# A change to a kernel

A Trainium2 kernel in Tile. Each change is traced through the code before it is run; then its result is given, and at the end why.

## The inputs

From the reference program:

~~~python
D_MODEL = 1024
BATCH = 1
SEQ = 256
DEPTH = 2
ATT_HEADS = 4
ATT_DIM = 64
ATT_QK = ATT_HEADS * 2 * ATT_DIM
ATT_WIDTH = ATT_HEADS * 2 * ATT_DIM
ROT_DIM = ATT_DIM // 4
ROPE_THETA = 500000.0
Q_BLOCK = 128
GDN_HEADS = 4
GDN_DK = 128
GDN_DV = 128
GDN_WIDTH = GDN_HEADS * GDN_DV
GDN_CONV_CH = 2 * GDN_HEADS * GDN_DK + GDN_WIDTH
CONV_K = 4
GDN_CHUNK = 64
IN_COLS = 2 * ATT_QK + ATT_WIDTH + GDN_CONV_CH + GDN_WIDTH + 2 * GDN_HEADS + 2 * D_MODEL
D_FF = 2816
N_EXPERTS = 8
TOP_K = 2
D_EXPERT = 3584
MOE_BLOCK = 256
NORM_EPS = 1e-6
MAX_POS_OFFSET = 4096
kernel_name = 'hybrid_diffattn_gdn_moe_block'
~~~

The reference program's inputs, by name, type and shape:

~~~text
x: float32 [1, 256, 1024]
positions: int32 [1, 256]
norm_mix_w: float32 [2, 1024]
w_in: float32 [2, 1024, 5640]
q_norm_w: float32 [2, 64]
k_norm_w: float32 [2, 64]
lam_vec: float32 [2, 4, 64]
subln_w: float32 [2, 128]
conv_w: float32 [2, 4, 1536]
a_log: float32 [2, 4]
dt_bias: float32 [2, 4]
gdn_norm_w: float32 [2, 128]
w_branch_a: float32 [2, 512, 1024]
w_branch_b: float32 [2, 512, 1024]
w_out: float32 [2, 1024, 1024]
norm_ffn_w: float32 [2, 1024]
ffn_w_gate_up: float32 [1, 1024, 5632]
ffn_w_down: float32 [1, 2816, 1024]
router_w: float32 [1, 1024, 8]
router_b: float32 [1, 8]
moe_w_gate_up: float32 [1, 8, 1024, 7168]
moe_w_down: float32 [1, 8, 3584, 1024]
~~~

## The kernel

This version passes the check below. Parts that the changes do not touch are left out, as marked.

~~~python
import math
from contextlib import ExitStack
import numpy as np
import concourse.bass as bass
import concourse.bacc as bacc
import concourse.tile as tile
from concourse import mybir
from concourse.bass_utils import run_bass_kernel_spmd
F32 = mybir.dt.float32
F32R = mybir.dt.float32r
I32 = mybir.dt.int32
AF = mybir.ActivationFunctionType
ALU = mybir.AluOpType
AX = mybir.AxisListType
P = 128
S = 256
NB = S // P
D = 1024
KD = D // P
# ... lines 20 to 31 left out
D_EXP = 3584
# ... lines 33 to 36 left out
K_TRI, K_IOTA, K_JLT, K_ROPE, K_TOK, K_KEPT = 0, 256, 384, 448, 456, 460
# ... lines 38 to 41 left out
HALF = P // 2
def few(q):
    return RANKS[q] >= 5
def shape_constants():
# ... lines 46 to 54 left out
    c[:, K_TOK:K_TOK + 4] = np.arange(P)[:, None] + np.array([0, P, S, 0])
    c[:, K_POS:K_POS + 8] = RANKS
    c[:, K_POS + 8:K_POS + 16] = [HALF if few(i) else P for i in range(N_EXP)]
# ... lines 58 to 61 left out
    for i, b in enumerate(LEVELS):
# ... lines 63 to 65 left out
class Even:
    def __init__(self, pool, small):
        self.pool, self.small = pool, small
    def tile(self, shape, dtype, past=0, **kw):
        n = math.prod(shape[1:])
        if past:
            return self.pool.tile([shape[0], n + 128], dtype, **kw)[:, past:past + n].rearrange("p (a b) -> p a b", a=shape[1])
        return (self.small if n % 64 else self.pool).tile(shape, dtype, **kw)
def build(ctx, tc, nc, A, out, upto=99):
    whp = hp = None
    PSUM = bass.MemoryType.PSUM
    cp = Even(ctx.enter_context(tc.tile_pool(name="cp", bufs=1)), ctx.enter_context(tc.tile_pool(name="cs", bufs=1)))
    rawp = ctx.enter_context(tc.tile_pool(name="rawp", bufs=NRAW))
    cb = ctx.enter_context(tc.tile_pool(name="cb", bufs=1))
    V, T, G, SC = nc.vector, nc.tensor, nc.gpsimd, nc.scalar
    x = cp.tile([P, NB, D], F32, name="x")
# ... lines 82 to 85 left out
    K = cp.tile([P, K_KEPT], F32, name="K")
    tri = K[:, K_TRI:K_TRI + 256]
    ones = K[:, K_TRI + 128:K_TRI + 256]
# ... lines 89 to 94 left out
    def psb(shape, name):
        return pp.tile(shape, F32, tag="b", bufs=3, name=name)
    def psc(shape, name, which=None):
        if which is None:
# ... lines 99 to 103 left out
    posi = cp.tile([P, NB], I32, name="posi")
    row = cp.tile([P, R_LV], F32, name="row")
    def late_constants():
        nc.sync.dma_start(K, A["consts"][:, 0:K_KEPT])
# ... lines 108 to 123 left out
    def split(raw_ap, shape, name):
        h = whp.tile(shape, F32R, tag="wh", name=f"wh_{name}")
        lo = whp.tile(shape, F32R, tag="wl", name=f"wl_{name}")
        n = shape[1] // pieces[0]
        for i in range(pieces[0]):
            q = slice(i * n, (i + 1) * n)
            SC.copy(h[:, q], raw_ap[:, q])
            V.tensor_tensor(lo[:, q], raw_ap[:, q], h[:, q], op=ALU.subtract)
        return h, lo
    def block(tag, name, shape=(P, UNIT), dtype=F32):
        return cb.tile(list(shape), dtype, tag=tag, name=name)
    ring, nraw, halves = [None] * NRAW, [0], [2]
    def load(src):
# ... lines 137 to 139 left out
        if tag is None:
            raw = rawp.tile([P, UNIT], F32, tag="raw", name=name)
# ... lines 142 to 148 left out
    class Parts:
# ... lines 150 to 154 left out
        def __init__(self, pool, l):
            self.pool, self.turns = pool, {}
            self.blocks = {f"c{i}": block(f"c{i}", f"blk{l}{i}") for i in range(8)}
        def tile(self, shape, dtype, name, tag=None, **kw):
            tag = tag or name
            if tag not in self.PLACES:
                return self.pool.tile(shape, dtype, name=name, tag=tag, **kw)
            i = self.turns.get(tag, 0)
            self.turns[tag] = i + 1
            where, o = self.PLACES[tag][i % len(self.PLACES[tag])]
            v = self.blocks[where][0:shape[0], o:o + math.prod(shape[1:])]
            dims = "abcd"[:len(shape) - 1]
            return v.rearrange(f"p ({' '.join(dims)}) -> p {' '.join(dims)}", **dict(zip(dims, shape[1:])))
    def weight_cols(w, u0, nk, name):
        subs = []
        for u in range(nk // 4):
            raw = load(w[u0 + u]).rearrange("p (k n) -> p k n", k=4)
            for s in range(2):
                h, lo = split(raw[:, 2 * s:2 * s + 2, :], [P, 2, 512], f"{name}_{u}_{s}")
                subs.append((4 * u + 2 * s, h, lo))
        return subs
    def weight_rows(w, u, name):
        raw = load(w[u]).rearrange("p (k n) -> p k n", k=2)
        return [split(raw[:, s, :], [P, D], f"{name}_{s}") for s in range(2)]
    class Stream:
# ... lines 180 to 183 left out
        def load_to(self, n):
            while len(self.raws) < min(n, len(self.units)):
                c, u = self.units[len(self.raws)]
                self.raws.append(load(c["w"][c["u0"] + u]).rearrange("p (k n) -> p k n", k=4))
        def split_to(self, n):
            while len(self.subs) < min(n, 2 * len(self.units)):
# ... lines 190 to 193 left out
                self.subs.append(split(raw, [P, 2, 512], f"{c['name']}_{u}_{i % 2}"))
        def run(self, done, now):
            i = 0
            for c in self.chunks:
                while c["need"] is not None and (c["need"] not in done or now[0] < done[c["need"]]):
# ... lines 199 to 201 left out
                if c["held"]:
# ... lines 203 to 213 left out
                for s in range(0 if c["held"] else nk // 2):
# ... lines 215 to 217 left out
                    for t in range(4):
                        if tok:
# ... lines 220 to 222 left out
                            first, last = k == 0, k == nk - 1
                            mm(o, ah[:, k, bs], wh[:, t // 2, :], first, False)
                            mm(o, ah[:, k, bs], wl[:, t // 2, :], False, False)
                            mm(o, al[:, k, bs], wh[:, t // 2, :], False, last)
                        else:
                            o = ps[t // 2][:, t % 2, :]
                            q = slice(t * P, (t + 1) * P)
                            for kk in range(2):
                                k = 2 * s + kk
                                first, last = k == 0, k == nk - 1
                                mm(o, wh[:, kk, q], ah[:, k, :], first and t % 2 == 0, False)
# ... lines 234 to 238 left out
    def interleave(chains, stream):
# ... lines 240 to 242 left out
        while live or fill is not None:
            for st in live:
                if st[2] is not None and st[2] in done:
                    st[1], st[2] = done[st[2]], None
                if st[2] is None and st[1] <= now[0]:
                    try:
                        r = next(st[0])
                    except StopIteration:
                        live.remove(st)
                        break
                    if isinstance(r, str):
                        st[2] = r
                    else:
                        now[0] += r[0]
                        st[1] = now[0] + r[1]
                    break
            else:
                if fill is not None:
                    try:
                        r = next(fill)
# ... lines 263 to 265 left out
                    now[0] += 0.2 if r is None else r
                else:
                    now[0] += 0.2
    def mm(o, lhsT, rhs, start, stop):
        T.matmul(o, lhsT, rhs, start=start, stop=stop)
    def wstat(subs, act, nt, ps, nk):
        ah, al = act
        for k0, wh, wl in subs:
            for t in range(nt):
                o = ps[t // 2][:, t % 2, :]
                cs_ = slice(t * P, (t + 1) * P)
                for kk in range(2):
                    k = k0 + kk
                    first, last = k == 0, k == nk - 1
                    mm(o, wh[:, kk, cs_], ah[:, k, :], first and t % 2 == 0, False)
# ... lines 281 to 284 left out
        V.tensor_scalar(a, src, scale, eps, op0=ALU.mult, op1=ALU.add)
# ... lines 286 to 293 left out
    def norm_scale(pool, tag, bufs):
# ... lines 295 to 301 left out
        V.scalar_tensor_tensor(a, ss[:, :, 0], D * EPS, ss[:, :, 1], op0=ALU.add, op1=ALU.add)
# ... lines 303 to 305 left out
    def turn_x(kp):
        ps = psb([P, 2, S], "pnt")
# ... lines 308 to 312 left out
    def turned(pool, w, name, past=0):
        if past:
            both = pool.tile([P, 2 * KD, S], F32R, past=past, tag="hh", name=f"hh_{name}")
            hh, hl = both[:, 0:KD, :], both[:, KD:2 * KD, :]
# ... lines 317 to 319 left out
        for kp in range(KD // 2):
# ... lines 321 to 324 left out
            for i in range(2):
                k = 2 * kp + i
                V.scalar_tensor_tensor(hl[:, k, :], ps[:, i, :], w[:, k:k + 1], hh[:, k, :], op0=ALU.mult, op1=ALU.subtract)
        return hh, hl
    def scales(pool):
        r = norm_scale(pool, "cs", 2)
        rc = pool.tile([P, NB], F32, name="rc")
        V.tensor_scalar(rc, r, math.sqrt(D), None, op0=ALU.mult)
# ... lines 333 to 346 left out
    def attention_constants(mp):
# ... lines 348 to 353 left out
        V.tensor_reduce(ls, lp.rearrange("p l a d -> p (l a) d"), axis=AX.X, op=ALU.add)
        SC.activation(ls, ls, AF.Exp)
        lsv = ls.rearrange("p (l a) -> p l a", a=2)
        V.tensor_tensor(nlam, lsv[:, :, 1], lsv[:, :, 0], op=ALU.subtract)
        for l in range(DEPTH):
            lam_init = 0.8 - 0.6 * math.exp(-0.3 * l)
            V.tensor_scalar(nlam[:, l:l + 1], nlam[:, l:l + 1], lam_init, None, op0=ALU.subtract)
        posf = cp.tile([P, NB], F32, name="posf")
        V.tensor_copy(posf, posi)
        inv = K[:, K_ROPE:K_ROPE + 8]
# ... lines 364 to 367 left out
        c1 = 6.28125
        c2 = float(np.float32(np.round((TWO_PI - c1) * 2.0 ** 21) / 2.0 ** 21))
        c3 = float(np.float32(TWO_PI - c1 - c2))
        MAGIC = 12582912.0
        for i, (off, add) in enumerate(((0.25, math.pi / 2), (0.0, 0.0))):
            n = cp.tile([P, NB, 8], F32, name=f"n{i}")
            V.tensor_scalar(n, ang, 1.0 / TWO_PI, off, op0=ALU.mult, op1=ALU.add)
            V.tensor_scalar(n, n, MAGIC, None, op0=ALU.add)
            V.tensor_scalar(n, n, MAGIC, None, op0=ALU.subtract)
# ... lines 377 to 384 left out
    def mixer(l, mp):
# ... lines 386 to 409 left out
        def conv(c, dst):
            def evict(ps):
                for i in range(2):
                    acc = mp.tile([P, 2, S], F32, tag="cv", bufs=2, name="cacc")
                    src = mp.tile([P, 2, S], F32, tag="cs", bufs=2, name="csrc")
                    V.tensor_tensor(src, ps[i], rB, op=ALU.mult)
                    for j in range(2):
                        t = 4 * c + 2 * i + j
                        SC.activation(acc[:, j, :], src[:, j, :], AF.Copy, scale=cw[:, 3, t:t + 1])
                        for sh in range(1, 4):
                            V.scalar_tensor_tensor(acc[:, j, sh:], src[:, j, :S - sh], cw[:, 3 - sh, t:t + 1],
                                                   acc[:, j, sh:], op0=ALU.mult, op1=ALU.add)
                    d = dst[:, 2 * i:2 * i + 2, :]
                    SC.activation(d, acc, AF.Tanh)
                    V.scalar_tensor_tensor(d, d, 1.0, acc, op0=ALU.add, op1=ALU.mult)
            return evict
        def square_sums(src, name):
            sq = mp.tile([P, HEADS, S], F32, tag="t4", bufs=2, name=f"sq{name}")
            SC.activation(sq, src, AF.Square)
            ps = psb([P, NB, HEADS], f"pss{name}")
# ... lines 430 to 433 left out
        def head_norm(b, po, bank, extra, name):
# ... lines 435 to 438 left out
            V.tensor_reduce(ss, sq, axis=AX.X, op=ALU.add)
            if extra is None:
# ... lines 441 to 444 left out
            on = mp.tile([P, HEADS, P], F32, name="on", **tmp)
            V.tensor_tensor(on, po, r[:, :, None].to_broadcast([P, HEADS, P]), op=ALU.mult)
            def turn():
# ... lines 448 to 451 left out
            return turn
        def gdn_pre(done, now):
            w8s = mp.tile([P, KD, 16], F32R, name="w8s")
            SC.copy(w8s[:, :, 0:8], w8)
            V.tensor_tensor(w8s[:, :, 8:16], w8, w8s[:, :, 0:8], op=ALU.subtract)
            pb = psb([16, S], "pb")
# ... lines 458 to 463 left out
            pb2 = psb([P, NB, 16], "pb2")
# ... lines 465 to 481 left out
            V.tensor_scalar(w1, w1, 1.0, None, op0=ALU.subtract)
# ... lines 483 to 493 left out
            pgc = psb([P, NB, HEADS], "pgc")
# ... lines 495 to 499 left out
            for hh in range(2):
                pr = psb([P, 2, S], "pr")
# ... lines 502 to 505 left out
                for i in range(2):
                    h = 2 * hh + i
                    V.scalar_tensor_tensor(E0[:, h, :], pr[:, i, :], gc[:, 0, h:h + 1], M[:, K_MUP:K_MUP + 256],
                                           op0=ALU.subtract, op1=ALU.add)
                    V.scalar_tensor_tensor(E1[:, h, :], pr[:, i, P:S], gc[:, 1, h:h + 1], M[:, K_MUP:K_MUP + 128],
                                           op0=ALU.subtract, op1=ALU.add)
# ... lines 512 to 521 left out
            for h in range(HEADS):
                pk = psb([P, S + P], "pk")
# ... lines 524 to 530 left out
        def solve(b):
            def chain(done, now):
# ... lines 533 to 541 left out
                V.tensor_tensor(Sb, idb, Nb, op=ALU.subtract)
                V.transpose(Tb.rearrange("p h c -> p (h c)"), Sb.rearrange("p h c -> p (h c)"))
                for i in range(1, len(LEVELS)):
                    Nb = level(i)
                    yield 0.85, 2.0
                    pX = psb([P, HEADS, P], "pX")
# ... lines 548 to 552 left out
                    pT = psb([P, HEADS, P], "pT")
                    for h in range(HEADS):
                        mm(pT[:, h, :], Si[:, b, h, :], X[:, h, :], True, True)
                    V.tensor_tensor(Tb, Tb, pT, op=ALU.subtract)
                    V.transpose(Sb.rearrange("p h c -> p (h c)"), Tb.rearrange("p h c -> p (h c)"))
                yield 0.43, 2.0
                pX = psb([P, HEADS, 32], "pX")
                X = mp.tile([P, HEADS, P], F32, tag=f"X{b}", name="X")
                pT = psb([P, HEADS, 32], "pT")
                pairs = [(slice(q, q + 32), slice(q + 32, q + 64)) for q in (0, 64)]
                for a, c in pairs:
# ... lines 564 to 567 left out
                for a, c in pairs:
# ... lines 569 to 574 left out
                pX = psb([P, HEADS, 64], "pX")
# ... lines 576 to 580 left out
                pS = psb([P, HEADS, 64], "pS")
# ... lines 582 to 587 left out
        def gdn_qk(done, now):
# ... lines 589 to 592 left out
            for h in range(HEADS):
                pq = psb([P, S + P], "pq")
# ... lines 595 to 600 left out
        def gdn_post(done, now):
            yield "cv"
            for b in range(NB):
                pv = psb([P, HEADS, P], "pv")
# ... lines 605 to 610 left out
            pU = psb([P, HEADS, P], "pU")
# ... lines 612 to 616 left out
            pR = psb([P, HEADS, P], "pR")
# ... lines 618 to 620 left out
            V.tensor_tensor(R, vm[:, 1, :, :], pR, op=ALU.subtract)
            yield 0.85, 1.3
            yield "A"
            po0 = psb([P, HEADS, P], "po0")
            for h in range(HEADS):
                mm(po0[:, h, :], E0[:, h, 0:P], vn[:, 0, h, :], True, True)
            turn0 = head_norm(0, po0, psb, qe, "b")
            yield 0.85, 0.0
            yield "S1"
            pU2 = psb([P, HEADS, P], "pU2")
# ... lines 631 to 634 left out
            po1 = psb([P, HEADS, P], "po1")
# ... lines 636 to 638 left out
            turn1 = head_norm(1, po1, psb, qe, "b")
# ... lines 640 to 644 left out
            for b, turn in enumerate((turn0, turn1)):
                pt_ = turn()
# ... lines 647 to 650 left out
                V.tensor_tensor(obl[:, :, bs], u, obh[:, :, bs], op=ALU.subtract)
# ... lines 652 to 656 left out
        def qk_evict(m):
            def evict(ps):
                rs = mp.tile([P, NB, 8], F32, tag="rs", bufs=2, name="rs")
                for b in range(NB):
# ... lines 661 to 664 left out
                    V.tensor_reduce(rs[:, b, :], sq, axis=AX.X, op=ALU.add)
# ... lines 666 to 674 left out
        def attention(done, now):
            yield "ak"
            for b in range(NB):
# ... lines 678 to 687 left out
                V.tensor_tensor(x1, rc, rb_, op=ALU.subtract)
# ... lines 689 to 699 left out
            def scores(h):
                pr_ = mp.tile([P, 2, S + P], F32, tag="pr_", bufs=2, name="pr_")
                st = mp.tile([P, 2, 2, NB], F32, tag="st", bufs=3, name="st")
# ... lines 703 to 709 left out
                V.tensor_reduce(st[:, 0, :, 0], pr_[:, :, 0:P], axis=AX.X, op=ALU.max)
                V.tensor_reduce(st[:, 0, :, 1], pr_[:, :, P:P + S], axis=AX.X, op=ALU.max)
                V.tensor_scalar(st[:, 0], st[:, 0], -0.125, None, op0=ALU.mult)
                for m in range(2):
                    for b in range(NB):
                        q = slice(0, P) if b == 0 else slice(P, P + S)
                        SC.activation(pr_[:, m, q], pr_[:, m, q], AF.Exp, bias=st[:, 0, m, b:b + 1], scale=0.125,
                                      accum_out=st[:, 1, m, b:b + 1])
                V.reciprocal(st[:, 1], st[:, 1])
                V.tensor_scalar(st[:, 1, 1, :], st[:, 1, 1, :], nlam[:, l:l + 1], None, op0=ALU.mult)
                for b in range(NB):
                    q = slice(0, P) if b == 0 else slice(P, P + S)
                    SC.activation(pr_[:, 1, q], pr_[:, 1, q], AF.Copy, scale=st[:, 1, 1, b:b + 1])
                    V.scalar_tensor_tensor(pr_[:, 0, q], pr_[:, 0, q], st[:, 1, 0, b:b + 1], pr_[:, 1, q],
                                           op0=ALU.mult, op1=ALU.add)
                return pr_
            def turn(h, pr_):
# ... lines 727 to 733 left out
            for h in range(HEADS):
                yield 1.3, 3.0
                nxt = scores(h + 1) if h + 1 < HEADS else None
                if nxt is not None:
# ... lines 738 to 740 left out
                turn(h, pr)
# ... lines 742 to 745 left out
            turns = []
            for b in range(NB):
# ... lines 748 to 752 left out
                turns.append(head_norm(b, po[b], psc, None, "a"))
# ... lines 754 to 756 left out
            for b in range(NB):
                pt_ = turns[b]()
                bs = slice(b * P, (b + 1) * P)
                SC.activation(oa[:, 0, :, bs], pt_, AF.Copy, scale=subw[:, l:l + 1])
                V.scalar_tensor_tensor(oa[:, 1, :, bs], pt_, subw[:, l:l + 1], oa[:, 0, :, bs], op0=ALU.mult, op1=ALU.subtract)
# ... lines 762 to 771 left out
        sg = {}
        def gate_evict(g, c):
            def evict(ps):
                tag, bufs = ((("t4", 2), ("kT", 1)), (("t4", 2), ("qT", 1)))[g][c]
                t = sg[g, c] = mp.tile([P, HEADS, S], F32, tag=tag, bufs=bufs, name=f"sg{g}{c}")
# ... lines 777 to 782 left out
        def yb_evict(c):
            def evict(ps):
                t = sg[1, c]
# ... lines 786 to 789 left out
        def ya_evict(c):
            def evict(ps):
# ... lines 792 to 794 left out
                ga, gb_, mh, ml = sg[0, c], sg[1, c], mg["h"], mg["l"]
                for i in range(2):
# ... lines 797 to 801 left out
                    V.scalar_tensor_tensor(ml[:, q2, :], ga[:, q, :], 0.5, mh[:, q2, :], op0=ALU.mult, op1=ALU.subtract)
# ... lines 803 to 809 left out
        def chunk(name, w, u0, nk, a, tok, evict, lat, need=None, held=False):
            return dict(name=name, w=w, u0=u0, nk=nk, act=a, tok=tok, evict=evict, lat=lat, need=need, held=held)
        class Late:
            def __init__(self, d, *keys):
                self.d, self.keys = d, keys
            def __iter__(self):
                v = self.d[self.keys[0]] if len(self.keys) == 1 else [self.d[k] for k in self.keys]
                return iter(v)
        wa, wb, wo = A["w_branch_a"][l], A["w_branch_b"][l], A["w_out"][l]
        stream = Stream([
# ... lines 820 to 835 left out
            chunk("wo1", wo, 2, KD, Late(mg, "h", "l"), True, out_evict(1), 0.0, held=True),
# ... lines 837 to 846 left out
    def ffn(l, fp):
# ... lines 848 to 851 left out
        po = [[psb([P, 512], f"pd{b}{n}") if (b, n) != (1, 1) else psc([P, 512], "pd11", 0) for n in range(2)]
# ... lines 853 to 858 left out
        def down(c, ah, al):
            w2 = weight_rows(wd, c, f"fd{c}")
            steps = [(s, n, b) for s in range(2) for n in range(2) for b in range(NB)]
            if 2 * c + 1 == nff - 1:
                steps.sort(key=lambda t: t[1:])
            for s, n, b in steps:
                wh, wl = w2[s]
                first, last = c + s == 0, 2 * c + s == nff - 1
                bs, ns = slice(b * P, (b + 1) * P), slice(512 * n, 512 * (n + 1))
                mm(po[b][n], ah[:, s, bs], wh[:, ns], first, False)
# ... lines 869 to 871 left out
        for c in range(nff // 2):
            pg, pu = [bank(f"pf{i}") for i in range(2)]
            wstat(weight_cols(wg, 2 * c, KD, f"fg{c}"), act, 4, [pg, pu], KD)
            gt = fp.tile([P, 2, S], F32, tag="gt", bufs=2, name="gt")
            up = fp.tile([P, 2, S], F32, tag="up", bufs=2, name="up")
            V.tensor_tensor(gt, pg, rB, op=ALU.mult)
            SC.activation(gt, gt, AF.Silu)
            V.tensor_tensor(up, pu, rB, op=ALU.mult)
            V.tensor_tensor(gt, gt, up, op=ALU.mult)
            ah = fp.tile([P, 2, S], F32R, tag="ah", bufs=3, name="ah")
            al = fp.tile([P, 2, S], F32R, tag="al", bufs=3, name="al")
            SC.copy(ah, gt)
            V.tensor_tensor(al, gt, ah, op=ALU.subtract)
            if pend:
                down(*pend)
            pend = (c, ah, al)
        down(*pend)
        with tc.high_priority():
            for n in range(2):
# ... lines 891 to 897 stand in the diff
            return tc.keep_in_program_order(ins)
        class Weights:
            def __init__(self, srcs, name):
                self.srcs, self.name = srcs, name
                self.raws, self.his, self.los = [], [], []
            def hi(self, n, first=None):
                while len(self.his) < min(n, len(self.srcs)):
                    i = len(self.his)
                    raw = load(source(*self.srcs[i]))
                    if first:
                        h = block(first, f"wh_{self.name}{i}", dtype=F32R)
                        SC.copy(h, raw)
                    else:
                        h = wp.tile([P, UNIT], F32R, tag="wh", bufs=4, name=f"wh_{self.name}{i}")
                        pin(SC.copy(h, raw))
                    self.raws.append(raw)
                    self.his.append(h)
            def lo(self, n):
                while len(self.los) < min(n, len(self.srcs)):
                    i = len(self.los)
                    self.hi(i + 1)
                    raw, h = self.raws[i], self.his[i]
                    if i % 3 == 0:
                        w = block("c7", f"wl_{self.name}{i}", dtype=F32R)
                    else:
                        w = wp.tile([P, UNIT], F32R, tag="wl", bufs=2, name=f"wl_{self.name}{i}")
                    pin(V.tensor_tensor(w, raw, h, op=ALU.subtract))
                    self.los.append(w)
            def take(self, i):
                self.hi(i + 4)
                self.lo(i + 3)
                return self.his[i], self.los[i]
        who = ep.tile([P, E], I32, name="who")
        number = [0] + [None] * (E - 1)
        def source(name, q, u):
            if number[q] is None:
                number[q] = nc.values_load(who[0:1, q:q + 1], engines=[mybir.EngineType.SP], min_val=0, max_val=E - 1)
            return A[name][number[q], u]
        def sources(order):
            srcs, prev = [], []
            for q, c in order:
# ... lines 939 to 947 stand in the diff
            nc.scalar.dma_start(wn, A["norm_moe"].partition_broadcast(P))
            V.tensor_scalar(wn, wn, math.sqrt(D), None, op0=ALU.mult)
            rw = ep.tile([P, KD, E], F32, name="rw")
            nc.scalar.dma_start(rw, A["router_w"].rearrange("p (k n) -> p k n", k=KD))
            wc = cols[:, V_FFN + 8 * l:V_FFN + 8 * l + 8]
            V.scalar_tensor_tensor(rw, rw, math.sqrt(D), wc[:, :, None].to_broadcast([P, KD, E]), op0=ALU.mult, op1=ALU.mult)
            hT = ep.tile([P, KD, S], F32, tag="hTe", bufs=2, name="hTr")
            xs = [ep.tile([P, D], F32, tag=("xs0", "hTf")[b], name=f"xs{b}") for b in range(NB)]
            pl = [psc([P, E], f"pl{b}", b) for b in range(NB)]
            ss = ep.tile([P, NB, 2], F32, name="nss")
            a = ep.tile([P, NB], F32, name="nra")
            r = ep.tile([P, NB], F32, name="nr")
            work = wp.tile([P, UNIT], F32, tag="wl", bufs=2, name="work")
            gt, eq = (work[:, i * NB * E * E:(i + 1) * NB * E * E].rearrange("p (b e j) -> p b e j", b=NB, e=E) for i in range(2))
            rank, lg, ex = (work[:, 2 * NB * E * E + i * NB * E:2 * NB * E * E + (i + 1) * NB * E].rearrange("p (b e) -> p b e", b=NB)
# ... lines 963 to 969 stand in the diff
            slot = ep.tile([P, NB, E], F32, name="slot")
            def scores(b, n):
                ns = slice(512 * n, 512 * (n + 1))
                ps = psb([P, 4, P], "pnt")
                for i in range(4):
                    T.transpose(ps[:, i, :], x[:, b, (4 * n + i) * P:(4 * n + i + 1) * P], ident)
                SC.copy(hT[:, 4 * n:4 * n + 4, b * P:(b + 1) * P], ps)
                sq = ep.tile([P, 512], F32, tag="eah", bufs=1, name="nsq")
                SC.activation(sq, x[:, b, ns], AF.Square, accum_out=ss[:, b, n:n + 1])
                for k in range(4 * n, 4 * n + 4):
                    mm(pl[b], hT[:, k, b * P:(b + 1) * P], rw[:, k, :], k == 0, k == KD - 1)
            def choose(b):
                c = slice(b, b + 1)
                V.scalar_tensor_tensor(a[:, c], ss[:, b, 0:1], D * EPS, ss[:, b, 1:2], op0=ALU.add, op1=ALU.add)
                G.tensor_tensor(r[:, c], a[:, c], mhalf, op=ALU.pow)
                V.scalar_tensor_tensor(lg[:, b, :], pl[b], r[:, c], rb, op0=ALU.mult, op1=ALU.add)
                lj, le = lg[:, b, None, :].to_broadcast([P, E, E]), lg[:, b, :, None].to_broadcast([P, E, E])
# ... lines 987 to 990 left out
                V.tensor_reduce(rank[:, b, :], gt[:, b], axis=AX.X, op=ALU.add)
                V.tensor_scalar(sel[:, b, :], rank[:, b, :], 1.5, None, op0=ALU.is_lt)
                pc = psa([P, E], "pc")
# ... lines 994 to 1006 left out
                weigh(b, 0)
            for b in range(NB):
                scores(b, 1)
                weigh(b, 1)
                choose(b)
        gate = ep.tile([P, NB, E], F32, name="gate")
        slotp = ep.tile([P, NB, E], F32, name="slotp")
        kp = ep.tile([P, 3 * E], F32, name="kp")
        nc.scalar.dma_start(kp, A["consts"][:, K_POS:K_COLS])
        iota2 = ep.tile([P, P], F32, name="iota2")
        halves2 = ep.tile([P, HALF], F32, name="halves2")
        for i in range(2):
            G.tensor_copy(iota2[:, HALF * i:HALF * (i + 1)], iota[:, 0:HALF])
        G.tensor_tensor(halves2, ident[:, 0:HALF], ident[:, HALF:P], op=ALU.add)
        held = ep.tile([P, NB, E, 3], F32, name="held")
        xd = dram.tile([S, D], F32, name="xd")
# ... lines 1023 to 1028 stand in the diff
            pcn = psb([P, E], "pcn")
            for b in range(NB):
                mm(pcn, ones, sel[:, b, :], b == 0, b == NB - 1)
            cnt = ep.tile([P, 2, E], F32, name="cnt")
            V.tensor_copy(cnt[:, 0], pcn)
            V.tensor_copy(cnt[:, 1], cnt[:, 0])
            V.tensor_scalar(cnt[:, 1, 0:1], cnt[:, 0, 0:1], float(S + 1), None, op0=ALU.add)
            cj, ce = cnt[:, 1, None, :].to_broadcast([P, E, E]), cnt[:, 1, :, None].to_broadcast([P, E, E])
            V.tensor_tensor(eq[:, 0], cj, ce, op=ALU.is_equal)
            V.tensor_tensor(gt[:, 0], cj, ce, op=ALU.is_gt)
            V.tensor_tensor(eq[:, 0], eq[:, 0], jlt, op=ALU.mult)
            V.tensor_tensor(gt[:, 0], gt[:, 0], eq[:, 0], op=ALU.add)
            V.tensor_reduce(cnt[:, 1], gt[:, 0], axis=AX.X, op=ALU.add)
            at = ep.tile([P, E, E], F32, name="at")
            ranks, most_, numbers = (kp[:, 8 * i:8 * i + 8] for i in range(3))
            V.tensor_tensor(at, cnt[:, 1, None, :].to_broadcast([P, E, E]), ranks[:, :, None].to_broadcast([P, E, E]), op=ALU.is_equal)
            def placed(out, v):
                V.tensor_tensor(gt[:, 0], at, v[:, None, :].to_broadcast([P, E, E]), op=ALU.mult)
                V.tensor_reduce(out, gt[:, 0], axis=AX.X, op=ALU.add)
# ... lines 1048 to 1050 left out
            V.tensor_tensor(cnt[:, 1], cnt[:, 1], most_, op=ALU.subtract)
            cmax = ep.tile([P, 1], F32, name="cmax")
            V.tensor_reduce(cmax, cnt[:, 1], axis=AX.X, op=ALU.max)
# ... lines 1054 to 1056 left out
            V.tensor_reduce(mx, lg, axis=AX.X, op=ALU.max)
            V.tensor_tensor(ex, lg, mx[:, :, None].to_broadcast([P, NB, E]), op=ALU.subtract)
            SC.activation(ex, ex, AF.Exp)
            V.scalar_tensor_tensor(ex, slot, 0.0, ex, op0=ALU.is_gt, op1=ALU.mult)
            V.tensor_reduce(mx, ex, axis=AX.X, op=ALU.add)
            V.reciprocal(mx, mx)
            V.tensor_tensor(ex, ex, mx[:, :, None].to_broadcast([P, NB, E]), op=ALU.mult)
            for b in range(NB):
                placed(gate[:, b, :], ex[:, b, :])
                placed(slotp[:, b, :], slot[:, b, :])
            V.tensor_copy(held[:, :, :, 0], K[:, K_TOK:K_TOK + 2, None].to_broadcast([P, NB, E]))
            V.memset(held[:, :, :, 1], 1.0)
            V.tensor_copy(held[:, :, :, 2], gate)
        def experts(off):
            sl, xt = slotp, xs
            if off:
                sl = ep.tile([P, NB, E], F32, name="slot2")
                for b in range(NB):
                    V.tensor_tensor(sl[:, b, :], slotp[:, b, :], kp[:, 8:16], op=ALU.subtract)
# ... lines 1076 to 1108 stand in the diff
                    for kq in range(0, KD, 4):
                        pg_ = psb([P, 4, n], "pgat")
                        if xg is not None:
                            for i in range(4):
                                T.transpose(pg_[:, i], xg[0:n, (kq + i) * P:(kq + i + 1) * P], ident[0:n, 0:n])
                        else:
                            for b in range(NB):
                                for i in range(4):
                                    mm(pg_[:, i], xt[b][:, (kq + i) * P:(kq + i + 1) * P], GM[:, b], b + i == 0, b + i == NB + 2)
                        pin(SC.copy(hs[:, kq:kq + 4, 0, :], pg_))
                        pin(V.tensor_tensor(hs[:, kq:kq + 4, 1, :], pg_, hs[:, kq:kq + 4, 0, :], op=ALU.subtract))
                    return hs, GM, rows
                return turn
            def unit(k):
                used[0] += 1
                return [w.rearrange("p (k n) -> p k n", k=k) for w in ws.take(used[0] - 1)]
            def mp(o, lhsT, rhs, start, stop):
                pin(T.matmul(o, lhsT, rhs, start=start, stop=stop))
            def products(o, parts, wh, wl, first, last):
                if len(parts) == 1:
                    mp(o, parts[0], wh, first, False)
                    mp(o, parts[0], wl, False, last)
                else:
                    mp(o, parts[0], wh, first, False)
                    mp(o, parts[0], wl, False, False)
                    mp(o, parts[1], wh, False, last)
            def gu(hTe, half, name):
                ps = psa([P, 512], f"p{name}")
                for u in range(2):
                    wh, wl = unit(4)
                    for kk in range(4):
                        k = 4 * u + kk
                        parts = [hTe[:, k].rearrange("p a s -> p (a s)")] if half else [hTe[:, k, 0, :], hTe[:, k, 1, :]]
                        products(ps, parts, wh[:, kk, :], wl[:, kk, :], k == 0, k == KD - 1)
                return ps
            def down(e, c, act, py):
                for t2 in range(0, 4, 2):
                    f0 = 4 * c + t2
                    order = [(s, n) for s in range(2) for n in range(2)]
                    if e == E - 1 and f0 + 2 == D_EXP // P:
                        order.sort(key=lambda t: t[1])
                    wh, wl = unit(2)
                    for s, n in order:
                        first, last = f0 + s == 0, f0 + s == D_EXP // P - 1
                        ns = slice(512 * n, 512 * (n + 1))
# ... lines 1154 to 1160 stand in the diff
                for r in range(0, P, n):
                    G.indirect_dma_start(out=acc[:, :], out_offset=bass.IndirectOffsetOnAxis(ap=ri[0:n, 1:2], axis=0),
                                         in_=ys[r:r + n, :], in_offset=None, compute_op=ALU.add)
            def turned_one_hot(GMe):
# ... lines 1165 to 1171 stand in the diff
                for n in range(2):
                    ns = slice(512 * n, 512 * (n + 1))
                    yh = ep.tile([P, 512], F32R, tag="eah", bufs=1, name="yh")
                    yl = ep.tile([P, 512], F32R, tag="eal", bufs=1, name="yl")
                    SC.copy(yh, py[n])
                    V.tensor_tensor(yl, py[n], yh, op=ALU.subtract)
                    for b in range(NB):
                        pso = psb([P, 512], "pso")
                        mm(pso, GT[:, b * P:(b + 1) * P], yh, True, False)
                        mm(pso, GT[:, b * P:(b + 1) * P], yl, False, True)
                        V.scalar_tensor_tensor(x[:, b, ns], pso, gate[:, b, e:e + 1], x[:, b, ns],
                                               op0=ALU.mult, op1=ALU.add)
                        if e == E - 1:
                            write(b, n)
            with tc.high_priority():
                have = gather(0)
            ws.hi(2)
            ws.lo(1)
            with tc.high_priority():
                have = {0: have()}
            if not off:
                gates()
            pend, later = [], []
            def finish():
                st, e, c, act = pend.pop()
                down(e, c, act, st["py"])
                if c == nch - 1:
                    if st["rows"]:
# ... lines 1200 to 1208 stand in the diff
            states, turns = {}, {}
            for v, (e, c) in enumerate(order):
# ... lines 1211 to 1220 stand in the diff
                g = ep.tile([P, 512], F32, tag="egt", bufs=1, name="egt")
                pin(SC.activation(g, pg_, AF.Copy if st["half"] else AF.Silu))
                pu_ = gu(st["hTe"], st["half"], f"u{e}")
                if st["half"]:
                    up = ep.tile([P, 512], F32, tag="eup", bufs=1, name="eup")
# ... lines 1226 to 1242 stand in the diff
                    pt_ = psb([P, 2, 4, HALF], "pef")
# ... lines 1244 to 1250 stand in the diff
                    def parts(a2=a2, sg=sg):
                        pin(SC.copy(a2[:, :, 0, :], sg))
                        pin(V.tensor_tensor(a2[:, :, 1, :], sg, a2[:, :, 0, :], op=ALU.subtract))
                    later.append(parts)
                    act = [a2.rearrange("p t a s -> p t (a s)")]
                else:
                    pt_ = psb([P, 4, NS], "pet")
                    for t in range(4):
                        pin(T.transpose(pt_[:, t, :], g[:, t * P:(t + 1) * P], ident))
                    act = [ep.tile([P, 4, NS], F32R, tag=t, bufs=1, name=t) for t in ("eah", "eal")]
                    pin(SC.copy(act[0], pt_))
                    pin(V.tensor_tensor(act[1], pt_, act[0], op=ALU.subtract))
                if c == 0:
                    if st["half"]:
                        st["py"] = [psa([P, 512], "pya"), psb([P, 512], "pyb")]
# ... lines 1266 to 1272 stand in the diff
        most = nc.values_load(cint[0:1, 0:1], min_val=0, max_val=S)
        with tc.If(most > NS):
            experts(NS)
    with ExitStack() as early:
        hp = Even(early.enter_context(tc.tile_pool(name="hp", bufs=1)), None)
        whp = early.enter_context(tc.tile_pool(name="whp", bufs=4))
        whp.tile([P, BESIDE], F32, tag="beside", bufs=1, name="beside")
        def beside(pool, small):
            pool.tile([P, 128 - BESIDE], F32, tag="beside", name="beside")
            return Even(pool, small)
        if upto >= 1:
            with tc.tile_pool(name="mp0", bufs=1) as mp, tc.tile_pool(name="ms0", bufs=1) as ms:
                pieces[0] = 2
                mixer(0, Parts(beside(mp, ms), 0))
        if upto >= 2:
            with tc.tile_pool(name="fp0", bufs=1) as fp, tc.tile_pool(name="fs0", bufs=1) as fs:
                pieces[0] = 1
                ffn(0, Even(fp, fs))
        if upto >= 3:
            with tc.tile_pool(name="mp1", bufs=1) as mp, tc.tile_pool(name="ms1", bufs=1) as ms:
                pieces[0] = 2
                mixer(1, Parts(beside(mp, ms), 1))
    if upto >= 4:
        with tc.tile_pool(name="wp", bufs=1) as wp, tc.tile_pool(name="over", bufs=1) as over, tc.tile_pool(name="ep", bufs=1) as ep, \
                tc.tile_pool(name="es", bufs=1) as es, \
# ... lines 1298 to 1305 stand in the diff
                write(b, n)
def program(arrays, upto=99):
    nc = bacc.Bacc("TRN2", target_bir_lowering=False, num_devices=1)
    A = {k: nc.dram_tensor(k, a.shape, mybir.dt.from_np(a.dtype), kind="ExternalInput").ap() for k, a in arrays.items()}
    out = nc.dram_tensor("out", (1, S, D), F32, kind="ExternalOutput").ap()
    with tile.TileContext(nc, schedule_with_timeline_sim=True) as tc, ExitStack() as ctx:
        build(ctx, tc, nc, A, out, upto)
    return nc
def host_arrays(inputs):
    f = {k: np.asarray(v) for k, v in inputs.items()}
    def col_units(w):
        k, n = w.shape
        t = w.reshape(k // 512, 4, P, n // 512, 512).transpose(3, 0, 2, 1, 4)
        return t.reshape(-1, P, UNIT)
    def row_units(w):
        return w.reshape(-1, 2, P, D).transpose(0, 2, 1, 3).reshape(-1, P, UNIT)
# ... lines 1322 to 1327 left out
    a["w_in"] = stack([col_units(np.concatenate([w[:, :C_BETA], w[:, C_GA:]], axis=1)) for w in w_in])
# ... lines 1329 to 1331 left out
    w = f["ffn_w_gate_up"][0].reshape(D, 2, D_FF // 256, 256).transpose(0, 2, 1, 3).reshape(D, 2 * D_FF)
# ... lines 1333 to 1349 left out
~~~

## The check

Each version is built for the chip and then run in the instruction-level simulator with its race detector on. The run must end, and the outputs must be finite and agree with the reference within bounds. A version can fail by a data race, a semaphore race, a deadlock, NaN or inf, wrong values, a read of memory that it has not written, or a refusal by the build. The simulator fills memory that was never written with NaN and refuses most reads of bytes that still belong to an earlier tile. Tile gives a tile its slot at its first write; tiles of one tag take their slots in the order in which the code first writes them, while other ready work may be reordered; a deadlock over slots is found when the kernel is built.

## Change 1, to the kernel above

~~~diff
--- before.py
+++ after.py
@@ -891,7 +891,7 @@
                 for b in range(NB):
                     xs = x[:, b, 512 * n:512 * (n + 1)]
                     V.tensor_tensor(xs, xs, po[b][n], op=ALU.add)
-    def moe(l, ep, wp, dram):
+    def moe(l, ep, wp, dram, over):
         NS, E = P, N_EXP
         nch = D_EXP // 512
         def pin(ins):
@@ -939,9 +939,33 @@
                 srcs += [("moe_w_gate_up", q, u + i) for u in (2 * c, 14 + 2 * c) for i in range(2)] + prev
                 prev = [("moe_w_down", q, 2 * c + i) for i in range(2)]
             return srcs + prev
+        def both(many, little, start, end):
+            at = {start + round(i * (end - start) / (len(little) - 1)): v for i, v in enumerate(little)}
+            many = iter(many)
+            return [at[v] if v in at else next(many) for v in range(len(at) + E * nch - len(little))]
         one = lambda q: [(q, c) for c in range(nch)]
-        pairs = one(0) + [(q + i, c) for q in range(1, E - 1, 2) for c in range(nch) for i in range(2)] + one(E - 1)
-        W = Weights(sources(pairs), "e")
+        mixed = both(*(sum([one(q) for q in range(E) if few(q) == f], []) for f in (False, True)), 3, E * nch - 3)
+        begin = {q: mixed.index((q, 0)) for q in range(E)}
+        end = {q: mixed.index((q, nch - 1)) for q in range(E)}
+        def plan():
+            todo, taken = {}, set()
+            prev = {}
+            for q in range(E):
+                prev[q] = max([p for p in range(q) if few(p) == few(q)], default=None)
+            for q in sorted(range(1, E), key=lambda q: begin[q]):
+                first = 1 if prev[q] is None else end[prev[q]] if few(q) else begin[prev[q]] + 1
+                for turn in range(begin[q] - 1, first - 1, -1):
+                    get = max(turn - 2, 1)
+                    if turn > get and not taken & set(range(get, turn)):
+                        break
+                else:
+                    raise AssertionError(q)
+                taken |= set(range(get, turn))
+                todo.setdefault(turn, []).insert(0, ("turn", q))
+                todo.setdefault(get, []).append(("get", q))
+            return todo
+        todo = plan()
+        W = Weights(sources(mixed), "e")
         W.hi(1, "c6")
         with tc.high_priority():
             wn = ep.tile([P, D], F32, tag="hTe", bufs=2, name="wn")
@@ -963,7 +987,7 @@
                             for i in range(3))
             sel = ep.tile([P, NB, E], F32, name="sel")
             slot0 = ep.tile([P, NB, 1], F32, name="slot0")
-            iota0 = ep.tile([P, P], F32, tag="GT", name="iota0")
+            iota0 = ep.tile([P, P], F32, tag="eup", name="iota0")
             iota = K[:, K_IOTA:K_IOTA + P]
             G.tensor_copy(iota0, iota)
             jlt = K[:, K_JLT:K_JLT + 64].rearrange("p (e j) -> p e j", e=E)
@@ -1023,6 +1047,7 @@
         acc = dram.tile([S + P, D], F32, name="acc")
         for b in range(NB):
             nc.scalar.dma_start(xd[b * P:(b + 1) * P, :], xs[b])
+            nc.scalar.dma_start(acc[b * P:(b + 1) * P, :], x[:, b, :])
         nc.scalar.dma_start(acc[S:S + P, :], x[:, 0, :])
         cint = ep.tile([P, 1], I32, name="cint")
         def gates():
@@ -1076,33 +1101,35 @@
                 xt = [ep.tile([P, D], F32, tag=("xs0", "hTf")[b], name=f"xt{b}") for b in range(NB)]
                 for b in range(NB):
                     nc.sync.dma_start(xt[b], xd[b * P:(b + 1) * P, :])
-            order = [v for q in range(E) for v in one(q)] if off else pairs
+            order = [v for q in range(E) for v in one(q)] if off else mixed
             ws = Weights(sources(order), "o") if off else W
             used = [0]
+            def places(e, GM):
+                ph = psb([P, 3], "pheld")
+                for b in range(NB):
+                    mm(ph, GM[:, b], held[:, b, e, :], b == 0, b == NB - 1)
+                rows = ep.tile([P, 3], F32, tag="rows", bufs=4, name="rows")
+                V.tensor_copy(rows, ph)
+                ri = ep.tile([P, 2], I32, tag="ri", bufs=4, name="ri")
+                V.tensor_copy(ri[:, 0:1], rows[:, 0:1])
+                empty = K[:, K_TOK + 2:K_TOK + 3]
+                V.tensor_tensor(rows[:, 1:2], rows[:, 1:2], empty, op=ALU.mult)
+                V.tensor_tensor(rows[:, 0:1], rows[:, 0:1], rows[:, 1:2], op=ALU.subtract)
+                V.tensor_tensor(ri[:, 1:2], rows[:, 0:1], empty, op=ALU.add)
+                return ri, rows
             def gather(e):
-                GM = ep.tile([P, NB, NS], F32, tag="GM", bufs=2, name="GM")
+                GM = ep.tile([P, NB, NS], F32, tag="GM", bufs=1, name="GM")
                 early, half = not off and e == 0, not off and few(e)
                 for b in range(NB):
                     place = slot0[:, b, :] if early else sl[:, b, e:e + 1]
                     V.tensor_tensor(GM[:, b], iota0 if early else iota2 if half else iota, place.to_broadcast([P, NS]), op=ALU.is_equal)
                 xg = rows = None
                 if not off and e:
-                    ph = psb([P, 3], "pheld")
-                    for b in range(NB):
-                        mm(ph, GM[:, b], held[:, b, e, :], b == 0, b == NB - 1)
-                    rows = ep.tile([P, 3], F32, tag="rows", bufs=4, name="rows")
-                    V.tensor_copy(rows, ph)
-                    ri = ep.tile([P, 2], I32, tag="ri", bufs=4, name="ri")
-                    V.tensor_copy(ri[:, 0:1], rows[:, 0:1])
-                    empty = K[:, K_TOK + 2:K_TOK + 3]
-                    V.tensor_tensor(rows[:, 1:2], rows[:, 1:2], empty, op=ALU.mult)
-                    V.tensor_tensor(rows[:, 0:1], rows[:, 0:1], rows[:, 1:2], op=ALU.subtract)
-                    V.tensor_tensor(ri[:, 1:2], rows[:, 0:1], empty, op=ALU.add)
+                    rows = places(e, GM)
                     xg = ep.tile([P, D], F32, tag="xs0", name="xg")
                     n = HALF if half else P
                     G.indirect_dma_start(out=xg[0:n, :], out_offset=None, in_=xd[:, :],
-                                         in_offset=bass.IndirectOffsetOnAxis(ap=ri[0:n, 0:1], axis=0))
-                    rows = (ri, rows)
+                                         in_offset=bass.IndirectOffsetOnAxis(ap=rows[0][0:n, 0:1], axis=0))
                 def turn():
                     n = HALF if half else P
                     hs = ep.tile([P, KD, 2, n], F32R, tag="hTf" if half else "hTe", bufs=1 if half else 2, name="hTe")
@@ -1154,7 +1181,7 @@
                         products(py[n], [a[:, t2 + s, :] for a in act], wh[:, s, ns], wl[:, s, ns], first, last)
             def add_rows(rows, half, py):
                 ri, w = rows
-                ys = ep.tile([P, D], F32, tag="xs0", name="ys")
+                ys = ep.tile([P, D], F32, name="ys")
                 for n in range(2):
                     pin(SC.activation(ys[:, 512 * n:512 * (n + 1)], py[n], AF.Copy, scale=w[:, 2:3]))
                 n = HALF if half else P
@@ -1165,7 +1192,7 @@
                 pgt = psb([P, S], "pgt")
                 for b in range(NB):
                     pin(T.transpose(pgt[:, b * P:(b + 1) * P], GMe[:, b, :], ident))
-                GT = ep.tile([P, S], F32R, tag="GT", bufs=1, name="GT")
+                GT = over.tile([P, S], F32R, tag="GT", bufs=1, name="GT")
                 pin(V.tensor_copy(GT, pgt))
                 return GT
             def scatter(e, GT, py):
@@ -1200,9 +1227,6 @@
                         add_rows(st["rows"], st["half"], st["py"])
                     else:
                         scatter(e, st["GT"], st["py"])
-                    if not off and e == 0:
-                        for b in range(NB):
-                            nc.scalar.dma_start(acc[b * P:(b + 1) * P, :], x[:, b, :])
                     if not off and e == E - 2:
                         for b in range(NB):
                             nc.gpsimd.dma_start(x[:, b, :], acc[b * P:(b + 1) * P, :])
@@ -1211,10 +1235,12 @@
                 if c == 0:
                     hTe, GMe, rows = have.pop(e)
                     half = not off and few(e)
-                    if off or e in (0, E - 1):
+                    if off or e == E - 1:
                         rows = None
                     states[e] = dict(hTe=hTe, GM=GMe, rows=rows, half=half)
                 st = states[e]
+                if not off and v == 1:
+                    st["rows"] = places(e, st["GM"])
                 pg_ = gu(st["hTe"], st["half"], f"g{e}")
                 while later:
                     later.pop()()
@@ -1226,17 +1252,11 @@
                     pin(SC.copy(up, pu_))
                 else:
                     pin(V.tensor_tensor(g, pu_, g, op=ALU.mult))
-                todo = {} if not off else {1: ("get", e + 1), 4: ("turn", e + 1)}
-                if not off:
-                    if e == 0:
-                        todo = {1: ("get", 1), 3: ("turn", 1), 4: ("get", 2), 6: ("turn", 2)}
-                    elif st["half"]:
-                        todo = {1: ("get", e + 1), 3: ("turn", e + 1), 4: ("get", e + 2), 6: ("turn", e + 2)}
-                what, q = todo.get(c, (None, E))
-                if q < E and what == "get":
-                    turns[q] = gather(q)
-                elif q < E:
-                    have[q] = turns.pop(q)()
+                for what, q in ([("get", e + 1)] if c == 1 else [("turn", e + 1)] if c == 4 else []) if off else todo.get(v, []):
+                    if what == "turn" and q < E:
+                        have[q] = turns.pop(q)()
+                    elif q < E:
+                        turns[q] = gather(q)
                 if pend:
                     finish()
                 if st["half"]:
@@ -1244,7 +1264,7 @@
                     for i, r in enumerate((g, up)):
                         for t in range(4):
                             pin(T.matmul(pt_[:, i, t, :], r[:, t * P:(t + 1) * P], halves2, start=i + t == 0, stop=i + t == 4))
-                    sg = ep.tile([P, 4, HALF], F32, tag="GT", bufs=1, name="esg")
+                    sg = ep.tile([P, 4, HALF], F32, tag="eup", bufs=1, name="esg")
                     pin(SC.activation(sg, pt_[:, 0], AF.Silu))
                     pin(V.tensor_tensor(sg, pt_[:, 1], sg, op=ALU.mult))
                     a2 = ep.tile([P, 4, 2, HALF], F32R, tag="ea2", bufs=1, name="ea2")
@@ -1266,7 +1286,7 @@
                     else:
                         st["py"] = [psc([P, 512], f"py{n}", n) for n in range(2)]
                 pend.append((st, e, c, act))
-                if c == nch - 3 and not st["rows"]:
+                if c == nch - 2 and (off or e == E - 1):
                     st["GT"] = turned_one_hot(st["GM"])
             finish()
         experts(0)
@@ -1298,8 +1318,8 @@
                 tc.tile_pool(name="dram", bufs=1, space=bass.MemoryType.DRAM) as dram:
             ring[:] = ["c3", "c1", "c2", "c0", "c4", "c5", "c6"] + [None] * NRAW
             nraw[0] = 0
-            over.tile([P, 384], F32, name="over")
-            moe(1, Even(ep, es), wp, dram)
+            over.tile([P, 128], F32, name="over")
+            moe(1, Even(ep, es), wp, dram, over)
     if upto < 4:
         for n in range(2):
             for b in range(NB):
~~~

### Trace

1. The hunks in order.
- `moe` takes the pool `over`.
- `mixed` replaces `pairs`; `plan()` builds `todo`, keyed by position v.
- `iota0` moves from tag `GT` to tag `eup`.
- `acc[0:256]` is filled from `x` up front.
- `places()` is split out of `gather`; tag `GM` goes from 2 slots to 1; `rows`, `ri` and PSUM tag `b` are touched.
- `ys` leaves tag `xs0` for its own tag, 4096 bytes per partition.
- `GT` moves to `over`.
- The fill of `acc` after expert 0 is removed.
- Expert 0 keeps rows and gets them from `places` at v == 1.
- The get/turn loop reads `todo`.
- `sg` moves to tag `eup`.
- `GT` is built at c == nch-2, for expert 7 or the `off` path.
- The tile `over` shrinks from 384 to 128 columns.

2. The order. nch = 3584/512 = 7, so there are 56 positions. The line defining `RANKS` is left out. `at` matches `ranks` with `is_equal` against ranks 0..7, so three entries satisfy `>= 5`. The old `pairs` with the branch `elif st["half"]` fetching e+1 and e+2 puts the few experts at the first place of each pair: 1, 3, 5. The old `pairs` leaves 0 and 7 outside the pairs, so they are taken as full. With that, little has 21 entries and many has 35.
Positions are 3 + round(2.5 i), rounding halves to even: 3, 5, 8, 11, 13, 15, 18 (expert 1); 21, 23, 25, 28, 31, 33, 35 (expert 3); 38, 41, 43, 45, 48, 51, 53 (expert 5). All 21 are distinct, and the range is 21 + 56 - 21 = 56.
The many experts fill the rest:
- Expert 0: 0, 1, 2, 4, 6, 7, 9.
- Expert 2: 10, 12, 14, 16, 17, 19, 20.
- Expert 4: 22, 24, 26, 27, 29, 30, 32.
- Expert 6: 34, 36, 37, 39, 40, 42, 44.
- Expert 7: 46, 47, 49, 50, 52, 54, 55.

3. `plan()` by hand, sorted by begin: 1, 2, 3, 4, 6, 5, 7.
- q=1: turn 2, get 1.
- q=2: turn 9, get 7.
- q=3: first = 18; turn 20, get 18.
- q=4: turn 21 gives {19,20}, which clashes, and so does turn 20; turn 19 clashes at 18; turn 18 gives {16,17}, so get 16.
- q=6: turn 33, get 31.
- q=5: first = 35; turn 37, get 35.
- q=7: turn 45, get 43.
No assertion fires. At v=18 the `insert(0, ...)` puts turn 4 before get 3, so `xg` of 4 (tag `xs0`, one slot) is read before `xg` of 3 is written. Each turn precedes its `have.pop(e)`.

4. Is `GM` with one slot read after its slot is taken? At v=1 (expert 0, c=1) `places(e, st["GM"])` stands above `pg_ = gu(...)`, and get 1 comes later in the same trip. The slot passes from GM0 to GM1 once that matmul has read. `held` and `slotp` are written in `gates()`, called before the loop. The last GM is expert 7's, from v=43, read by `turned_one_hot` at (7,5) = v=54, and no gather lies between. In the `off` path, GM of e+1 is written at (e,1) and the `GT` of e is built at (e,5)? In the order traced, that reads GM of e after the first write of GM of e+1, which needs the same slot.

5. That question, followed through the `off` path. The order is one expert after another.
- `gather(0)` writes GM0 and its turn reads it.
- At (0,1), `turns[1] = gather(1)` allocates `GM = ep.tile(..., tag="GM", bufs=1)` and writes GM1 with the `is_equal`.
- At (0,4), the turn of expert 1 reads GM1: `xg` is None, so `mm(pg_[:, i], xt[b]..., GM[:, b], ...)` runs.
- At (0,5), `if c == nch - 2 and (off or e == E - 1)` calls `turned_one_hot(st["GM"])`, which transposes GM0.
GM1 gets the one slot only when GM0 is released, which is after those transposes. The transposes do not read GM1, so plain data flow would allow them to go first. They are wrapped in `pin(T.transpose(...))`, which is `tc.keep_in_program_order`, a chain with the pinned matmuls of `gu` and `down`.

6. Is there a cycle through the pins? The turn at (0,4) ends with `pin(SC.copy(hs[:, kq:kq + 4, 0, :], pg_))` and `pin(V.tensor_tensor(hs..., pg_, ...))`, both depending on GM1 through `pg_`. Later in trip (0,4), `pin(SC.copy(act[0], pt_))` and `pin(V.tensor_tensor(act[1], ...))` are pinned behind them on ScalarE and VectorE.
At (0,5), `pin(SC.activation(g, pg_, Silu))` follows, then `finish()` runs `down(0, 4, act, ...)`, whose pinned matmuls read that `act`. The pinned transposes `pt_` of `g` follow, and only then the pinned transposes of GM0.
The chain runs: GM1 write → gather matmuls → pinned `hs` copy → pinned `act[0]` copy of (0,4) → pinned `down` matmuls → pinned GM0 transposes → release of GM0 → GM1 write. It closes on itself. With two slots, GM1 took the second slot, and GM2 at (1,1) came after GM0's transposes. That change from `bufs=2` to `bufs=1` is what removes the way out. The body of `with tc.If(most > NS): experts(NS)` is traced and scheduled at build whatever `most` is at run time. The Trainium skill does not say how `keep_in_program_order` is implemented. The name and its use on every such instruction show an order kept among them.

7. Tag `eup`. `iota0` is read only in `gather(0)`, before the first `up` at v=3. In a half trip `up` is written, read by the `halves2` matmuls, and `sg` is written from `pt_` afterwards. `sg` is read in `later` at the next trip, after the first `gu`, ahead of the next `up`. The slot needs 2048 bytes as before.

8. `hTf` and `hTe`. Turn 3 at v=20 follows the last `gu` of expert 1 at v=18, and turn 5 at v=37 follows v=35. For `hTe` with two slots, turn 4 at v=18 takes expert 0's slot, which has been free since v=9. Turn 6 at v=33 takes expert 2's, and turn 7 at v=45 takes expert 4's.

9. The `py` banks. Expert 0 finishes (0,6) at v=10, before `psc` is written for expert 2 at v=11. Expert 1 finishes at v=19, and expert 3 starts at v=21. One half expert holds a `psa` and a `psb` tile at a time.

10. Values through `acc`. The reload of `x` fires when expert 6 finishes, at v=45. Expert 5 ends at v=53, and its `add_rows` reaches `acc` at v=54, after the reload. Whether expert 5's share is lost depends on lines left out near the final write and on the left-out `RANKS`. If it is lost, the result is wrong values, met only after a successful build.

11. Space. `ys` adds 4096 bytes and `GM` saves 1024. Tag `GT` leaves `ep`, saving 1024, and `over` stays at 512 + 1024 = 1536. The net growth is 2048 bytes, and the total cannot be formed from the printed lines.

12. Weighing. The slot cycle on `GM` in the `off` branch holds on every schedule and is met when the kernel is built, so it ranks first. A space refusal is possible but not shown. The late add of expert 5 would come only at run time. The forecast is a deadlock found by the build.

Verdict before the run: it deadlocks (chance of passing: 7 in 100).

### Result

The version deadlocked.

~~~text
DeadlockException: Deadlock detected!
Tile GM_14314 (needed by I-14315, InstTensorTensor from kernel.py::1125) is waiting for a slot of tag 'GM' (without tag= or offset=, a tile's tag is its name) of pool 'ep' (bufs=1); all of that tag's slots are held by GM_14107.
Tile raw361_14579 (needed by I-14580, InstDMACopy from kernel.py::146) is waiting for a slot of tag 'c3' of pool 'cb' (bufs=1); all of that tag's slots are held by raw349_14335.
Tile raw362_14607 (needed by I-14608, InstDMACopy from kernel.py::146) is waiting for a slot of tag 'c1' of pool 'cb' (bufs=1); all of that tag's slots are held by raw350_14363.
Tile raw363_14625 (needed by I-14626, InstDMACopy from kernel.py::146) is waiting for a slot of tag 'c2' of pool 'cb' (bufs=1); all of that tag's slots are held by raw351_14381.
Tile raw364_14646 (needed by I-14647, InstDMACopy from kernel.py::146) is waiting for a slot of tag 'c0' of pool 'cb' (bufs=1); all of that tag's slots are held by raw352_14402.
Tile raw365_14664 (needed by I-14665, InstDMACopy from kernel.py::146) is waiting for a slot of tag 'c4' of pool 'cb' (bufs=1); all of that tag's slots are held by raw353_14420.
Tile raw366_14706 (needed by I-14707, InstDMACopy from kernel.py::146) is waiting for a slot of tag 'c5' of pool 'cb' (bufs=1); all of that tag's slots are held by raw354_14439.
Tile raw367_14724 (needed by I-14725, InstDMACopy from kernel.py::146) is waiting for a slot of tag 'c6' of pool 'cb' (bufs=1); all of that tag's slots are held by raw355_14457.
Tile raw359_14542 (needed by I-14543, InstDMACopy from kernel.py::146) is waiting for a slot of tag 'raw' of pool 'rawp' (bufs=5); all of that tag's slots are held by raw347_14295, raw348_14317, raw356_14485, raw357_14503, raw358_14524.
Tile wh_o14_14383 (needed by I-14384, InstTensorCopy from kernel.py::912) is waiting for a slot of tag 'wh' of pool 'wp' (bufs=4); all of that tag's slots are held by wh_o10_14297, wh_o11_14319, wh_o12_14337, wh_o13_14365.
[cut]
~~~

## Trying a fix

Steps 4 to 6 found it: `GM_14314`, expert 1's mask, needs the one `GM` slot that `GM_14107`, expert 0's, keeps until `turned_one_hot` at c == 5. The `raw` and `wh_o14` waits likely follow. Transposing at c == 0 frees the slot before the next `gather`, without a second slot.

~~~diff
--- before.py
+++ after.py
@@ -1287,5 +1287,5 @@
                         st["py"] = [psc([P, 512], f"py{n}", n) for n in range(2)]
                 pend.append((st, e, c, act))
-                if c == nch - 2 and (off or e == E - 1):
+                if (off or e == E - 1) and c == (0 if off else nch - 2):
                     st["GT"] = turned_one_hot(st["GM"])
             finish()
~~~

With `off`, `GM` of e is last read at the end of trip (e,0), before `gather(e + 1)` at c == 1. The one `GT` slot is free: `finish()` in that trip has already run `scatter` of e-1. No byte is added. Step 10's loss is unlikely: the old gets of e+1 and e+2 fit few experts 2, 4 and 6, so 6 finishes last before the reload. Space remains unproven. Chance of passing: 80 in 100.

The patched version passed the check.

The run confirms that with the transposes at c == 0 the `off` path builds and the whole version passes; the patched version was not run on a chip. It does not show by which chain the old order closed. Whether the check's inputs enter the `tc.If` body cannot be told from the printed lines, so the pass shows that the `off` path builds, not that its values were checked. The patch cures the fault and keeps the single `GM` slot, giving up only the later `GT` build in the `off` path. Expert 7's build stays at `nch - 2`, with no gather between the write of its `GM` and that read.

## Why change 1 failed

With one slot, a tile's last read must not depend on the next tile of its tag, through data or through pinned order. The rule comes from the code and the message. In the `off` path of the passing kernel `bufs=2` gave the second `GM` its own slot, and the read at `nch - 3` = 4 came before `gather(2)`, at c == 1 of the next expert, needed the first slot again.

On a chip. The build stops while the instructions are being ordered, so no program exists and nothing reaches a chip.

The trace in hindsight. Steps 5 and 6 decided it: the one `GM` slot in the `off` path. The `wh_o` names confirm that path, and the message shows that the `tc.If` body is scheduled at build. Step 6 rested on the name `keep_in_program_order`, and the message shows the stall at chunk 2, earlier than its chain through chunk 4. There the next VectorE instruction traced after the waiting `GM` writes is a pinned weight subtraction, which likely stands behind them and closes the same cycle by a shorter path.

Step 2 is false in naming the few experts 1, 3, 5. In the old code expert 0 already fetches 1 and 2, so the half experts that fetch e+1 and e+2 must be 2, 4 and 6. The positions hold, but steps 2, 3, 4, 8 and 9 swap the experts within each pair. Step 10 is false, and so is the late add of expert 5 in step 12. Expert 5 finishes at v=45 and expert 6 at v=54, so the reload at `e == E - 2`, which the patched version keeps, follows every `add_rows`.

The patched version differs in one line and adds no bytes, so the space doubt of step 11 is closed.

To carry over. When a tag drops to `bufs=1`, or the last read of one of its tiles moves later, check in every branch that uses the tag, `tc.If` bodies included, that this read comes before the first write of the tile that next takes its slot, or does not depend on that write by any route, such as data, pinned program order or the order in which tiles of another tag are first written.
